# Hybrid layer: sparse attention, retention, gated convolution and dilated attention

A Trainium2 kernel in Tile, and a series of changes to it. Each change is traced through the code, then its result is given.

Projection weights arrive in chunks of 512 rows by DMA on the sync queue; `prep` splits each into a high part and a remainder, and TensorE accumulates three products per slice in PSUM. `project_both` runs the first two projections together, loads `xT` block by block, scales each block by the gain into `lhs`, and sums squares in `sqs[0]` so that `rstd` is known when the results are evacuated. Later projections carry attention, retention and convolution work as `extra` pieces between their chunks. PSUM's eight banks are shared by tags `mm` (three), `sc` (two), `tr` (two) and `o` (one). The scheduler derives waits from reads and writes in code order, and hands out slots per tag at the first write of a tile.

## The inputs

The reference program's inputs, by name, type and shape:

~~~text
x: float32 [1, 256, 2048]
ev_norm: float32 [1, 2048]
ev_w_in: float32 [1, 2048, 7704]
ev_w_out: float32 [1, 2048, 2048]
ev_ret_norm: float32 [1, 8, 128]
ev_nsa_q_norm: float32 [1, 128]
ev_nsa_k_norm: float32 [1, 3, 128]
ev_cmp_pos_k: float32 [1, 32, 128]
ev_cmp_pos_v: float32 [1, 32, 128]
ev_cmp_k_w1: float32 [1, 4096, 128]
ev_cmp_k_w2: float32 [1, 128, 128]
ev_cmp_v_w1: float32 [1, 4096, 128]
ev_cmp_v_w2: float32 [1, 128, 128]
od_norm: float32 [1, 2048]
od_w_in: float32 [1, 2048, 8192]
od_w_out: float32 [1, 1536, 2048]
od_dw_w: float32 [1, 31, 1024]
od_dw_b: float32 [1, 1024]
od_conv_norm_g: float32 [1, 1024]
od_conv_norm_b: float32 [1, 1024]
od_dil_q_norm: float32 [1, 128]
od_dil_k_norm: float32 [1, 128]
~~~

## The kernel

This version passes the check below. Parts that the changes do not touch are left out, as marked.

~~~python
import math
from contextlib import ExitStack
import ml_dtypes
import numpy as np
import concourse.bacc as bacc
import concourse.bass as bass
import concourse.tile as tile
from concourse import mybir
from concourse._compat import with_exitstack
from concourse.bass_utils import run_bass_kernel_spmd
F32 = mybir.dt.float32
F32R = mybir.dt.float32r
BF16 = mybir.dt.bfloat16
AF = mybir.ActivationFunctionType
ALU = mybir.AluOpType
AX = mybir.AxisListType
PSUM = bass.MemoryType.PSUM
D = 2048
S = 256
KT = D // 128
HD = 128
SCALE = HD ** -0.5
EPS = 1e-6
NEG = -1e30
N_CMP = 15
CMP_LEN = 32
CMP_STRIDE = 16
CONV_K = 31
PAD = CONV_K - 1
DILS = (1, 4, 16)
MMB = 3
WARM = 38
HPO = 2000
EV_WIDE = [(5120, 5632), (5632, 6144), (6144, 6656), (4608, 5120),
           (0, 512), (1024, 1536), (2048, 2560), (512, 1024), (1536, 2048), (2560, 3072),
           (6680, 7192), (7192, 7704), (3072, 3584), (3584, 4096)]
EV_NARROW = (6656, 6680, 4096, 4608)
NARROW = 268
PACKS = {
    "pa": (("ident", 128), ("posk", 32), ("posv", 32), ("kng", 3), ("qng", 1), ("anyv", 2), ("w2k", 128), ("w2v", 128)),
    "pb": (("cosT", 256), ("sinT", 256), ("od_norm", 16), ("dww", 248), ("dwb", 8), ("dqg", 1), ("dkg", 1),
           ("cng", 8), ("cnb", 8)),
    "pm": (("cmpmask", 256), ("cmask", 256), ("dmsk", 768)),
}
OD_WIDE = [(1024, 1536), (0, 512), (1536, 2048), (512, 1024),
# ... lines 46 to 48 left out
def hybrid_kernel(ctx: ExitStack, tc: tile.TileContext, a: dict, out: bass.AP):
    nc = tc.nc
    pool = lambda name, bufs=1, **kw: ctx.enter_context(tc.tile_pool(name=name, bufs=bufs, **kw))
    const = pool("const")
    xtp = pool("xt", 4)
    wp = pool("w", 5)
    hp = pool("h", 17)
    pp = pool("probs", 2)
    sp = pool("scratch", 1)
    st = pool("stats", 2)
    ps = pool("psum", 1, space=PSUM)
    def row_bcast(src, n):
        return bass.AP(tensor=src.tensor, offset=src.offset, ap=[[0, 128], [1, n]])
    small = {}
    def load_pack(name, after=None):
        t = const.tile([128, sum(n for _, n in PACKS[name])], BF16 if name == "pm" else F32, name=name)
        if after is not None:
            nc.gpsimd.tensor_copy(t[:, 0:1], after)
        nc.sync.dma_start(t, a[name])
        o = 0
        for key, n in PACKS[name]:
            small[key] = t[:, o:o + n]
            o += n
    def prep(src, n, cut=None, half=None):
        with tc.high_priority(offset=HPO):
            parts = []
            for hf in range(2):
                raw = wp.tile([128, 2, 512], F32, name="raw", tag="raw")
                wh = wp.tile([128, 2, 512], F32R, name="wh", tag="wh")
                wl = wp.tile([128, 2, 512], F32R, name="wl", tag="wl")
                if cut:
                    for k in range(2):
                        nc.sync.dma_start(raw[:, k, :n], src[:, 2 * hf + k, :])
                        cut(2 * hf + k)
                else:
                    nc.sync.dma_start(raw[:, :, :n], src[:, 2 * hf:2 * hf + 2, :])
                    if half:
                        half(hf)
                for k in ((0, 1), (1, 2)) if cut else ((0, 2),):
                    k = slice(*k)
                    r = raw[:, k, :n]
                    nc.scalar.copy(wh[:, k, :n], r)
                    nc.vector.tensor_sub(wl[:, k, :n], r, wh[:, k, :n].bitcast(F32))
                parts.append((wh, wl))
        return parts
    def project(src, n, lhs, evac, korder=None, lazy=None, extra=None, cut=None,
                flip=False):
        nch = src.shape[0]
        acc = [ps.tile([128, 512], F32, name=f"mm{t}", tag="mm", bufs=MMB) for t in range(2)]
        order = korder or list(range(nch))
        for i, c in enumerate(order):
            if lazy:
                lazy(c)
            parts = prep(src[c], n, cut=(lambda k: cut(c, k)) if cut and i < 3 else None)
            xh, xl = lhs[c]
            for hf in range(2):
                wh, wl = parts[hf]
                for t in range(2):
                    for j in range(2):
                        for k in range(2):
                            kk = 2 * hf + k
                            first = i == 0 and kk == 0
                            last = i == nch - 1 and kk == 3
                            if flip:
                                cs = slice((2 * t + j) * 128, (2 * t + j) * 128 + 128)
                                o = acc[t][:, j * S:j * S + S]
                                kw = dict(skip_group_check=True)
                                nc.tensor.matmul(o, wh[:, k, cs], xh[:, kk, :], start=first and j == 0, stop=False, **kw)
                                nc.tensor.matmul(o, wl[:, k, cs], xh[:, kk, :], start=False, stop=False, **kw)
                                nc.tensor.matmul(o, wh[:, k, cs], xl[:, kk, :], start=False, stop=last, **kw)
                            elif j == 0:
                                ts = slice(t * 128, t * 128 + 128)
                                o = acc[t][:, :n]
                                nc.tensor.matmul(o, xh[:, kk, ts], wh[:, k, :n], start=first, stop=False)
                                nc.tensor.matmul(o, xh[:, kk, ts], wl[:, k, :n], start=False, stop=False)
                                nc.tensor.matmul(o, xl[:, kk, ts], wh[:, k, :n], start=False, stop=last)
                        if flip == "fine" and i == nch - 1 and hf == 1:
                            with tc.high_priority(offset=HPO):
                                evac(2 * t + j, acc[t][:, j * S:j * S + S])
                    if flip != "fine" and i == nch - 1 and hf == 1:
                        with tc.high_priority(offset=HPO):
                            evac(t, acc[t])
            for f in (extra or {}).get(i, ()):
                f()
    mhalf = const.tile([128, 16], F32, name="mhalf")
    nc.gpsimd.memset(mhalf, -0.5)
    warm = const.tile([128, 16], F32, name="warm")
    with tc.high_priority(offset=2 * HPO):
        nc.scalar.activation(warm, mhalf, AF.Copy)
    nc.gpsimd.tensor_copy(mhalf, warm)
    heat = const.tile([128, 128], BF16, name="heat")
    with tc.high_priority(offset=2 * HPO):
        nc.vector.memset(heat, 0.0)
        cold = ps.tile([128, 512], F32, name="cold", tag="o")
        for i in range(WARM):
            nc.tensor.matmul(cold[:, :128], heat, heat, start=True, stop=True)
    def rsqrt(ss, n, width, name):
        ms = st.tile([128, 16], F32, name=name + "m", tag="ms")
        rs = st.tile([128, 16], F32, name=name, tag="rs", bufs=4)
        nc.gpsimd.tensor_scalar(ms[:, :n], ss, 1.0 / width, EPS, op0=ALU.mult, op1=ALU.add)
        nc.gpsimd.tensor_tensor(rs[:, :n], ms[:, :n], mhalf[:, :n], op=ALU.pow)
        return rs[:, :n]
    ones = const.tile([128, 1], F32, name="ones")
    nc.gpsimd.memset(ones, 1.0)
    evn = const.tile([128, KT], F32, name="evn")
    xT = const.tile([128, KT, S], F32, name="xT")
    sqs = [None]
    def norm_block(b, gain, first=False):
        xh = xtp.tile([128, 4, S], F32R, name="xh", tag="xh")
        xl = xtp.tile([128, 4, S], F32R, name="xl", tag="xl")
        for k in range(4):
            x, g = xT[:, 4 * b + k, :], gain[:, 4 * b + k:4 * b + k + 1]
            if first and k == 0:
                nc.vector.tensor_scalar(xh[:, k, :], x, g, None, op0=ALU.mult)
            else:
                nc.scalar.activation(xh[:, k, :], x, AF.Copy, scale=g)
            nc.vector.scalar_tensor_tensor(xl[:, k, :], x, g, xh[:, k, :].bitcast(F32),
                                           op0=ALU.mult, op1=ALU.subtract)
        return xh, xl
    def square_block(b):
        if b == 0:
            sqs[0] = hp.tile([128, S], F32, name="sqs", tag="h")
        sq = hp.tile([128, 4, S], F32, name="sqb", tag="h")
        nc.scalar.activation(sq, xT[:, 4 * b:4 * b + 4, :], AF.Square)
        nc.vector.tensor_add(sq[:, 0:2, :], sq[:, 0:2, :], sq[:, 2:4, :])
        if b == 0:
            nc.vector.tensor_add(sqs[0], sq[:, 0, :], sq[:, 1, :])
        else:
            nc.vector.tensor_add(sq[:, 0, :], sq[:, 0, :], sq[:, 1, :])
            nc.vector.tensor_add(sqs[0], sqs[0], sq[:, 0, :])
    def token_squares(tot):
        pt = ps.tile([128, 512], F32, name="tr", tag="tr", bufs=2)
        for t in range(2):
            nc.tensor.matmul(pt[:, t:t + 1], tot[:, t * 128:(t + 1) * 128], ones, start=True, stop=True)
        return pt[:, :2]
    def token_rstd(tot, name):
        ms = st.tile([128, 16], F32, name=name + "m", tag="ms")
        nc.vector.tensor_scalar(ms[:, :2], tot, 1.0 / D, EPS, op0=ALU.mult, op1=ALU.add)
        r = const.tile([128, 2], F32, name=name)
        nc.gpsimd.tensor_tensor(r, ms[:, :2], mhalf[:, :2], op=ALU.pow)
        return r
    ones128 = const.tile([128, 128], F32, name="ones128")
    nc.gpsimd.memset(ones128, 1.0)
    def token_row(r, name):
        dg = sp.tile([128, 1024], F32, name="sq", tag="sq")
        for t in range(2):
            nc.vector.tensor_scalar(dg[:, t * 128:(t + 1) * 128], ident, r[:, t:t + 1], None, op0=ALU.mult)
        pt = ps.tile([128, 512], F32, name="tr", tag="tr", bufs=2)
        nc.tensor.matmul(pt[:, :S], ones128, dg[:, :S], start=True, stop=True)
        row = const.tile([128, S], F32, name=name)
        nc.scalar.copy(row, pt[:, :S])
        return row
    lhs = []
    with tc.high_priority(offset=4 * HPO):
        nc.scalar.dma_start(evn, a["ev_norm"])
    def load_x(b, k0=0, k1=4):
        nc.sync.dma_start(xT[:, 4 * b + k0:4 * b + k1, :], a["xT"][:, 4 * b + k0:4 * b + k1, :])
    def project_both(srcs, accs, evacs):
        nch = srcs[0].shape[0]
        for c in range(nch):
            for q in range(2):
                begin = c == 0 and q == 0
                parts = prep(srcs[q][c], 512, cut=(lambda k: load_x(0, k, k + 1)) if begin else None,
                             half=(lambda hf: load_x(c, 2 * hf, 2 * hf + 2)) if c and q == 0 else None)
                with tc.high_priority(offset=HPO):
                    if begin:
                        lhs.append(norm_block(0, evn, first=True))
                    elif q == 0:
                        lhs.append(norm_block(c, evn))
                if q == 0 and c == nch - 1:
                    square_block(c)
                xh, xl = lhs[c]
                for hf in range(2):
                    if q == 0 and c == nch - 1 and hf == 1:
                        rstd.append(token_rstd(token_squares(sqs[0]), "rstd1"))
                    wh, wl = parts[hf]
                    for t, k in [(t, k) for k in range(2) for t in range(2)] if begin else \
                            [(t, k) for t in range(2) for k in range(2)]:
                        kk = 2 * hf + k
                        last = c == nch - 1 and kk == 3
                        ts = slice(t * 128, t * 128 + 128)
                        o = accs[q][t]
                        nc.tensor.matmul(o, xh[:, kk, ts], wh[:, k, :], start=c == 0 and kk == 0, stop=False)
                        nc.tensor.matmul(o, xh[:, kk, ts], wl[:, k, :], start=False, stop=False)
                        nc.tensor.matmul(o, xl[:, kk, ts], wh[:, k, :], start=False, stop=last)
                        if last:
                            with tc.high_priority(offset=HPO):
                                evacs[q](t, o)
                if q == 0 and c < nch - 1:
                    square_block(c)
    def htile(name):
        return hp.tile([128, 2, 512], F32, name=name, tag="h")
    def evac_to(dst, n=512, off=0, rs=None):
        def f(t, p):
            r = rs if rs is not None else rstd[0]
            nc.scalar.activation(dst[:, t, off:off + n], p[:, :n], AF.Copy, scale=r[:, t:t + 1])
        return f
    def head_norm(view, nh, name):
        sq = sp.tile([128, 1024], F32, name="sq", tag="sq")
        sqv = sq[:, :2 * nh * 128].rearrange("p (t h d) -> p t h d", t=2, h=nh)
        nc.scalar.activation(sqv, view, AF.Square)
        ss = st.tile([128, 16], F32, name=name + "ss", tag="ss")
        nc.vector.reduce_sum(ss[:, :2 * nh], sq[:, :2 * nh * 128].rearrange("p (g d) -> p g d", d=128), axis=AX.X)
        rs = rsqrt(ss[:, :2 * nh], 2 * nh, HD, name + "rs")
        rb = rs.rearrange("p (t h) -> p t h", t=2).unsqueeze(3).to_broadcast([128, 2, nh, 128])
        nc.vector.tensor_mul(view, view, rb)
    def trans_tile():
        return ps.tile([128, 512], F32, name="tr", tag="tr", bufs=2)
    def transpose4(blocks):
        pt = trans_tile()
        for i, b in enumerate(blocks):
            nc.tensor.transpose(pt[:, i * 128:(i + 1) * 128], b, ident)
        return pt
    ew, ewn = a["ew"], a["ewn"]
    rstd = []
    hkv = htile("hkv")
    hs = [htile(f"hs{i}") for i in range(2)]
    both = ps.tile([128, 1024], F32, name="both", tag="sc")
    project_both(ew, ([ps.tile([128, 512], F32, name=f"mm{t}", tag="mm", bufs=MMB) for t in range(2)],
                      [both[:, :512], both[:, 512:]]), (evac_to(hkv), evac_to(hs[0])))
    load_pack("pa")
    load_pack("pm", rstd[0][:, 0:1])
    load_pack("pb", rstd[0][:, 0:1])
    ident, cmpmask, cmask = small["ident"], small["cmpmask"], small["cmask"].rearrange("p (a k) -> p a k", a=2)
    posk = small["posk"]
    posv = small["posv"]
    kng = small["kng"]
    tT = hp.tile([128, 4, S], F32, name="tT", tag="h")
    for i in range(2):
        pt = transpose4([hkv[:, t, (2 * i + g) * 128:(2 * i + g + 1) * 128] for g in range(2) for t in range(2)])
        nc.vector.tensor_copy(tT[:, 2 * i:2 * i + 2, :].rearrange("p a b -> p (a b)"), pt)
    blks = []
    for i, pos in enumerate((posk, posv)):
        blk = hp.tile([128, CMP_LEN, 2 * N_CMP], F32, name=f"blk{i}", tag="h")
        for g in range(2):
            src = tT[:, 2 * i + g, :]
            win = bass.AP(tensor=src.tensor, offset=src.offset,
                          ap=[list(src.ap[0]), [1, CMP_LEN], [CMP_STRIDE, N_CMP]])
            nc.vector.tensor_tensor(blk[:, :, g * N_CMP:(g + 1) * N_CMP], win,
                                    pos.unsqueeze(2).to_broadcast([128, CMP_LEN, N_CMP]), op=ALU.add)
        for c in range(2):
            b = hp.tile([128, 16, 64], F32R, name=f"bhl{i}{c}", tag="h")
            nc.gpsimd.memset(b.bitcast(F32), 0.0)
            v = blk[:, 16 * c:16 * c + 16, :]
            nc.scalar.copy(b[:, :, 0:30], v)
            nc.vector.tensor_sub(b[:, :, 32:62], v, b[:, :, 0:30].bitcast(F32))
            blks.append(b)
    kcT = const.tile([128, 2, 2, 16], F32R, name="kcT")
    vcmp = const.tile([128, 2, 128], F32R, name="vcmp")
    nc.gpsimd.memset(kcT.bitcast(F32), 0.0)
    hid = [None]
    def compress(i, c):
        def f():
            parts = prep(a["w1k" if i == 0 else "w1v"][c], 512)
            if c == 0:
                hid[0] = ps.tile([128, 512], F32, name="cmph", tag="o")
            b = blks[2 * i + c]
            o = hid[0][:64, :128]
            for j in range(16):
                k, cs = (j // 4) % 2, slice(128 * (j % 4), 128 * (j % 4) + 128)
                for w in parts[j // 8]:
                    nc.tensor.matmul(o, b[:, j, :], w[:, k, cs], start=(c == 0 and j == 0 and w is parts[0][0]),
                                     stop=(c == 1 and j == 15 and w is parts[1][1]))
            if c == 1:
                hidden(o, "gk" if i == 0 else "gv")
        return f
    hold = {}
    def hidden(o, name):
        lo = st.tile([32, 128], F32, name=name + "l", tag="hidl", bufs=1)
        gk = st.tile([32, 128], F32, name=name, bufs=1)
        nc.scalar.copy(lo, o[32:64, :])
        nc.vector.tensor_add(gk, o[0:32, :], lo)
        nc.scalar.activation(gk, gk, AF.Gelu_apprx_tanh)
        hold[name] = gk
    def turn(name):
        pt = trans_tile()
        nc.tensor.transpose(pt[:, :30], hold[name][:30], ident[:30, :30])
        return pt
    def k_turned():
        pt = turn("gk")
        gT = hold["gkT"] = st.tile([128, 32], F32, name="gkT", bufs=1)
        nc.vector.tensor_copy(gT[:, :30], pt[:, :30])
    def k_normed():
        pk = ps.tile([128, 1024], F32, name="cmpk", tag="sc")
        nc.tensor.matmul(pk[:30, :128], hold["gkT"][:, :30], w2k, start=True, stop=True)
        kc = hold["kc"] = st.tile([32, 128], F32, name="kc", bufs=1)
        nc.vector.tensor_copy(kc[:30], pk[:30, :128])
        scr = sp.tile([128, 1024], F32, name="sq", tag="sq")
        ss = st.tile([128, 16], F32, name="kcss", tag="ss")
        nc.scalar.activation(scr[:30, :128], kc[:30], AF.Square, accum_out=ss[:30, 0:1])
        ms = st.tile([128, 16], F32, name="kcms", tag="ms")
        rs = st.tile([128, 16], F32, name="kcrs", tag="rs", bufs=4)
        nc.gpsimd.tensor_scalar(ms[:30, :1], ss[:30, :1], 1.0 / HD, EPS, op0=ALU.mult, op1=ALU.add)
        nc.gpsimd.tensor_tensor(rs[:30, :1], ms[:30, :1], mhalf[:30, :1], op=ALU.pow)
        nc.vector.tensor_scalar(kc[:30], kc[:30], rs[:30, :1], None, op0=ALU.mult)
    def k_done():
        pt = trans_tile()
        nc.tensor.transpose(pt[:, :30], hold["kc"][:30], ident[:30, :30])
        pv = pt[:, :30].rearrange("p (g n) -> p g n", g=2)
        nc.scalar.activation(kcT[:, :, 0, :N_CMP], pv, AF.Copy, scale=kng[:, 0:1])
        nc.vector.scalar_tensor_tensor(kcT[:, :, 1, :N_CMP], pv, kng[:, 0:1], kcT[:, :, 0, :N_CMP].bitcast(F32),
                                       op0=ALU.mult, op1=ALU.subtract)
    def v_turned():
        pt = turn("gv")
        gv4 = hold["gv4"] = hp.tile([128, 2, 4, 32], F32, name="gv4", tag="h")
        nc.gpsimd.memset(gv4, 0.0)
        for g in range(2):
            nc.vector.tensor_copy(gv4[:, g, :, :N_CMP],
                                  pt[:, g * N_CMP:(g + 1) * N_CMP].unsqueeze(1).to_broadcast([128, 4, N_CMP]))
    def v_done():
        pv = ps.tile([128, 512], F32, name="cmpv", tag="o")
        for g in range(2):
            nc.tensor.matmul(pv[:, g * 128:(g + 1) * 128], hold["gv4"][:, g, :, :].rearrange("p a b -> p (a b)"), w2v,
                             start=True, stop=True)
        vf = vcmp.rearrange("p g e -> p (g e)")
        nc.scalar.copy(vf, pv[:, :256])
        nc.vector.tensor_sub(vf[32:64], pv[32:64, :256], vf[32:64].bitcast(F32))
# ... lines 366 to 369 left out
    kh = hp.tile([128, 2, 512], F32R, name="kh", tag="h")
    kl = hp.tile([128, 2, 512], F32R, name="kl", tag="h")
    vh = hp.tile([128, 2, 2, 256], F32R, name="vh", tag="h")
    vl = hp.tile([128, 2, 2, 256], F32R, name="vl", tag="h")
    def split(hi, lo, src, g=None):
        if g is None:
            nc.scalar.copy(hi, src)
            nc.vector.tensor_sub(lo, src, hi.bitcast(F32))
        else:
            nc.scalar.activation(hi, src, AF.Copy, scale=g)
            nc.vector.scalar_tensor_tensor(lo, src, g, hi.bitcast(F32), op0=ALU.mult, op1=ALU.subtract)
    for br in range(2):
        h = hs[br]
# ... lines 383 to 386 left out
        for g in range(2):
            pt = trans_tile()
            for t in range(2):
                nc.tensor.transpose(pt[:, t * 128:(t + 1) * 128], h[:, t, g * 128:(g + 1) * 128], ident)
            kv = lambda x: x[:, g, :].rearrange("p (t b k) -> p t b k", t=2, b=2)[:, :, br, :]
            split(kv(kh), kv(kl), pt[:, :256].rearrange("p (t k) -> p t k", t=2), kng[:, 1 + br:2 + br])
    gates = const.tile([128, 2, 24], F32, name="gates")
    qh, ql = [], []
    for i in range(2):
        h = htile(f"nq{i}")
        if i == 0:
            def evac_gates(t, p, h=h):
                nc.scalar.activation(gates[:, t, :], p[:, :24], AF.Sigmoid, scale=rstd[0][:, t:t + 1])
                nc.scalar.activation(h[:, t, :244], p[:, 24:NARROW], AF.Copy, scale=rstd[0][:, t:t + 1])
            project(ewn[0], NARROW, lhs, evac_gates,
                    extra={0: [k_turned, compress(1, 1)], 1: [k_normed], 2: [k_done, v_turned], 3: [v_done]})
            nc.vector.tensor_mul(gates[:, :, 0:8], gates[:, :, 0:8], anyv.unsqueeze(2).to_broadcast([128, 2, 8]))
            project(ewn[1], NARROW, lhs, evac_to(h, NARROW, 244))
        else:
            project(ew[3], 512, lhs, evac_to(h))
        head_norm(h.rearrange("p t (h d) -> p t h d", d=128), 4, f"qn{i}")
        qh.append(hp.tile([128, 4, S], F32R, name=f"qh{i}", tag="h"))
        ql.append(hp.tile([128, 4, S], F32R, name=f"ql{i}", tag="h"))
# ... lines 410 to 413 left out
    pc = ps.tile([128, 1024], F32, name="pcs", tag="sc")
# ... lines 415 to 421 left out
    pcs = sp.tile([128, 1024], F32, name="pc", tag="sq")
    pcsv = pcs[:, :512].rearrange("p (a n) -> p a n", n=32)
    low = pcs[:, 512:768].rearrange("p (a n) -> p a n", n=16)
    nc.vector.tensor_tensor(low, pcv[:, :, 16:32], cmpmask.rearrange("p (a n) -> p a n", n=16), op=ALU.add)
    nc.gpsimd.memset(pcsv[:, :, 16:32], 0.0)
    pcw = pcsv[:, :, 0:16]
    nc.vector.tensor_tensor(pcw, pcv[:, :, 0:16], low, op=ALU.add)
    cm = st.tile([128, 16], F32, name="cm")
    nc.vector.reduce_max(cm, pcw, axis=AX.X)
    nc.vector.tensor_tensor(pcw, pcw, cm.unsqueeze(2).to_broadcast([128, 16, 16]), op=ALU.subtract)
    nc.scalar.activation(pcw, pcw, AF.Exp, scale=SCALE)
    csum = st.tile([128, 16], F32, name="csum")
    nc.vector.reduce_sum(csum, pcsv[:, :, :N_CMP], axis=AX.X)
    nc.vector.reciprocal(csum, csum)
    nc.vector.tensor_mul(csum.rearrange("p (t h) -> p t h", t=2), csum.rearrange("p (t h) -> p t h", t=2),
                         gates[:, :, 0:8])
    nc.vector.tensor_mul(pcw, pcw, csum.unsqueeze(2).to_broadcast([128, 16, 16]))
    pch = hp.tile([128, 4, 128], F32R, name="pch", tag="h")
    pcl = hp.tile([128, 4, 128], F32R, name="pcl", tag="h")
    pt = transpose4([pcs[:, i * 128:(i + 1) * 128] for i in range(4)])
    split(pch.rearrange("p a b -> p (a b)"), pcl.rearrange("p a b -> p (a b)"), pt)
    pst = [hp.tile([128, 4, 2, 128], F32R, name=f"pst{g}", tag="h") for g in range(2)]
    for h in range(8):
        g, r = h // 4, slice(32 * (h % 4), 32 * (h % 4) + 32)
        for n, src in enumerate((pch, pch, pcl)):
            v = src[r].rearrange("p (t g) k -> p t g k", t=2)[:, :, g, :]
            (nc.vector.tensor_copy if n else nc.scalar.copy)(pst[g][32 * n:32 * n + 32, h % 4], v)
    COMBOS = [(0, 0, 0), (0, 0, 1), (1, 0, 0), (1, 0, 1), (1, 1, 0), (1, 1, 1)]
    def nsa_head(h, pTh, pTl):
        g, j, e = h // 4, h % 4, h % 2
        sc = ps.tile([128, 1024], F32, name="sc", tag="sc")
# ... lines 453 to 458 left out
        nm = st.tile([128, 4], F32, name="nm", bufs=3)
        p = pp.tile([128, 768], F32, name="p", tag="p")
        sm = st.tile([128, 4], F32, name="sm", bufs=3)
        cut = lambda x, b: (x[:, 512 + b * 128:640 + b * 128].unsqueeze(1),
                            x[:, :512].rearrange("p (t b k) -> p t b k", t=2, b=2)[:, :, b, :])
        for b in range(2):
            for t in range(2):
                nc.vector.tensor_tensor_reduce(out=cut(p, b)[t], in0=cut(sc, b)[t], in1=cmask[:, 1 - t:, :], scale=1.0,
                                               scalar=NEG, op0=ALU.add, op1=ALU.max,
                                               accum_out=nm[:, 2 * t + b:2 * t + b + 1])
        nc.vector.tensor_scalar(nm, nm, -SCALE, None, op0=ALU.mult)
        for b in range(2):
            for t in range(2):
                i = 2 * t + b
                nc.scalar.activation(cut(p, b)[t], cut(p, b)[t], AF.Exp, bias=nm[:, i:i + 1], scale=SCALE,
                                     accum_out=sm[:, i:i + 1])
        nc.vector.reciprocal(sm, sm)
        gv_ = gates[:, :, 8:24].rearrange("p t (b h) -> p t b h", b=2)[:, :, :, h]
        nc.vector.tensor_mul(sm.rearrange("p (t b) -> p t b", t=2), sm.rearrange("p (t b) -> p t b", t=2), gv_)
        for b in range(2):
            for t in range(2):
                nc.vector.tensor_scalar(cut(p, b)[t], cut(p, b)[t], sm[:, 2 * t + b:2 * t + b + 1], None, op0=ALU.mult)
        for c0, blocks in ((2, (0, 1, 2, 3)), (0, (4, 5))):
            pt = trans_tile()
# ... lines 483 to 505 left out
    def nsa_piece(h):
        def f():
            if h % 4 == 0:
                no.append(hp.tile([128, 4, S], F32, name=f"no{h // 4}", tag="h"))
            if h % 2 == 0:
                for n in ("h", "l"):
                    npt[n] = pp.tile([128, 6, 2, 128], F32R, name="pT" + n, tag="pT")
            nsa_head(h, npt["h"], npt["l"])
            if h % 2:
                po = ps.tile([128, 512], F32, name="po", tag="o")
                nsa_pair(h - 1, npt["h"], npt["l"], po)
                e = h % 4
                nc.scalar.copy(no[h // 4][:, e - 1:e + 1, :].rearrange("p a b -> p (a b)"), po)
        return f
    pieces = [nsa_piece(h) for h in range(8)]
    def take(chunks):
        return {c: [pieces.pop(0)] for c in chunks if pieces}
    rrow = token_row(rstd[0], "rrow")
    cosR = small["cosT"]
    sinR = small["sinT"]
    nc.gpsimd.tensor_mul(cosR, cosR, rrow)
    nc.gpsimd.tensor_mul(sinR, sinR, rrow)
    def evac_rotary(T):
        rot = hp.tile([128, 4, S], F32, name="rot", tag="h")
        def f(b, p):
            hs = slice(2 * b, 2 * b + 2)
            pv = p.rearrange("p (h s) -> p h s", h=2)
            cb, sb = (x.unsqueeze(1).to_broadcast([128, 2, S]) for x in (cosR, sinR))
            nc.scalar.copy(rot[0:64, hs, :], pv[64:128])
            nc.scalar.copy(rot[64:128, hs, :], pv[0:64])
            nc.vector.tensor_tensor(T[:, hs, :], pv, cb, op=ALU.mult)
            nc.gpsimd.tensor_tensor(rot[:, hs, :], rot[:, hs, :], sb, op=ALU.mult)
            nc.gpsimd.tensor_add(T[:, hs, :], T[:, hs, :], rot[:, hs, :])
        return f
    ros = []
    def ret_piece(hf, h, rqT, rkT, v, dm, gr, hold):
        def f():
            sc = ps.tile([128, 1024], F32, name="rsc", tag="sc")
            nc.tensor.matmul(sc[:, :256], rkT[:, h, :128], rqT[:, h, :], start=True, stop=True)
            nc.tensor.matmul(sc[:, 256:384], rkT[:, h, 128:], rqT[:, h, 128:], start=True, stop=True)
            sT = pp.tile([128, 768], F32, name="sT", tag="p")
            nc.vector.tensor_mul(sT[:, :256], sc[:, :256], dm[:, h, :])
            nc.vector.tensor_mul(sT[:, 256:384], sc[:, 256:384], dm[:, h, :128])
            if h == 0:
                ros.append(htile(f"ro{hf}"))
            if h % 2 == 0:
                hold[0] = ps.tile([128, 512], F32, name="rpo", tag="o")
# ... lines 553 to 565 left out
    for hf in range(2):
        qk = []
        for i in range(2):
            T = hp.tile([128, 4, S], F32, name=f"rT{i}_{hf}", tag="h")
            qk.append(T)
            project(ew[4 + 3 * hf + i], 512, lhs, evac_rotary(T), extra=take((1,3)), flip=True)
        v = htile(f"rv{hf}")
        project(ew[6 + 3 * hf], 512, lhs, evac_to(v), extra=take((1,3)))
        dm = hp.tile([128, 4, S], F32, name=f"dm{hf}", tag="h")
        nc.sync.dma_start(dm, a["dmask"][:, 4 * hf:4 * hf + 4, :])
        gr = hp.tile([128, 512], F32, name=f"gret{hf}", tag="h")
# ... lines 577 to 579 left out
    def mix_block(src):
        xh = xtp.tile([128, 4, S], F32R, name="xh", tag="xh")
        xl = xtp.tile([128, 4, S], F32R, name="xl", tag="xl")
        for j in range(2):
            pt = transpose4([src[:, t, (2 * j + k) * 128:(2 * j + k + 1) * 128] for k in range(2) for t in range(2)])
            hv = xh[:, 2 * j:2 * j + 2, :].rearrange("p a b -> p (a b)")
            nc.scalar.copy(hv, pt)
            nc.vector.tensor_sub(xl[:, 2 * j:2 * j + 2, :].rearrange("p a b -> p (a b)"), pt, hv.bitcast(F32))
        return xh, xl
    def gated(src, dst, row):
        z = hp.tile([128, 4, S], F32, name="z", tag="h")
        xh = xtp.tile([128, 4, S], F32R, name="xh", tag="xh")
        xl = xtp.tile([128, 4, S], F32R, name="xl", tag="xl")
        def f(t, p):
            hs = slice(2 * t, 2 * t + 2)
            times_row(z[:, hs, :], p, row)
            nc.scalar.activation(z[:, hs, :], z[:, hs, :], AF.Silu)
            nc.vector.tensor_mul(z[:, hs, :], z[:, hs, :], dst[:, hs, :])
            split(xh[:, hs, :], xl[:, hs, :], z[:, hs, :])
        project(src, 512, lhs, f, extra=take(range(4)), flip=True)
        return xh, xl
    def times_row(dst, p, row):
        nc.vector.tensor_tensor(dst, p.rearrange("p (k s) -> p k s", k=2),
                                row.unsqueeze(1).to_broadcast([128, 2, S]), op=ALU.mult)
    mix = [gated(ew[10 + i], no[i], rrow) for i in range(2)]
    for i in range(2):
        z = htile(f"z{i}")
        def evac_z(t, p, z=z, o=ros[i]):
            nc.scalar.activation(z[:, t, :], p, AF.Silu, scale=rstd[0][:, t:t + 1])
            nc.vector.tensor_mul(o[:, t, :], o[:, t, :], z[:, t, :])
        project(ew[12 + i], 512, lhs, evac_z, extra=take(range(4)))
        mix.append(mix_block(ros[i]))
    lhs = mix
    odn = small["od_norm"]
    def residual(k0, k1, p):
        sl = xT[:, k0:k1, :].rearrange("p k s -> p (k s)")
        nc.vector.tensor_add(sl, p, sl)
    nxt = []
    for n in range(4):
        project(a["ewo"][n], 512, lhs, lambda t, p, n=n: residual(4 * n + 2 * t, 4 * n + 2 * t + 2, p), flip=True)
        with tc.high_priority(offset=HPO):
            nxt.append(norm_block(n, odn))
        square_block(n)
    lhs = nxt
    rstd2 = token_rstd(token_squares(sqs[0]), "rstd2")
    ow = a["ow"]
    dww = small["dww"].rearrange("p (c k) -> p c k", c=8)
# ... lines 627 to 634 left out
    def conv(ct, k0, k1):
        src, dst = apad[ct // 4][:, ct % 4, :], acc[ct // 4][:, ct % 4, :]
        w, b = dww[:, ct, :], dwb[:, ct:ct + 1]
        if ct % 4 < 3:
            if ct % 4 == 0 and k0 == 0:
                cps[0] = ps.tile([128, 1024], F32, name="cps", tag="sc")
# ... lines 641 to 649 left out
        for k in range(k0, k1):
# ... lines 651 to 653 left out
            tap = sp.tile([128, S], F32, name="tap", tag="tap", bufs=4)
# ... lines 655 to 662 left out
        def piece(i):
            def f():
                for s_ in steps[i * len(steps) // 16:(i + 1) * len(steps) // 16]:
                    conv(*s_)
                conv(4 * hf + 3, 2 * i, min(2 * i + 2, CONV_K))
            return f
        return [piece(i) for i in range(16)]
    apad, acc = [], []
    for hf in range(2):
        sg = hp.tile([128, 4, S], F32, name=f"sg{hf}", tag="h")
        au = hp.tile([128, 4, S], F32, name=f"au{hf}", tag="h")
        ap_ = pp.tile([128, 4, S + PAD], F32, name=f"apad{hf}", tag="pT")
        nc.gpsimd.memset(ap_[:, :, :PAD], 0.0)
        def evac_g(t, p, sg=sg):
            v = sg[:, 2 * t:2 * t + 2, :]
            times_row(v, p, rrow2)
            nc.scalar.activation(v, v, AF.Sigmoid)
        def evac_u(t, p, sg=sg, au=au, ap_=ap_):
            hs = slice(2 * t, 2 * t + 2)
            times_row(au[:, hs, :], p, rrow2)
            nc.gpsimd.tensor_mul(ap_[:, hs, PAD:], au[:, hs, :], sg[:, hs, :])
# ... lines 684 to 686 left out
        acc.append(hp.tile([128, 4, S], F32, name=f"acc{hf}", tag="h"))
        pieces += conv_pieces(hf)
    def channel_sum(a0, a1):
        t = hp.tile([128, 4, S], F32, name="chsum", tag="h")
        nc.gpsimd.tensor_add(t, a0, a1)
        nc.gpsimd.tensor_add(t[:, 0:2, :], t[:, 0:2, :], t[:, 2:4, :])
        nc.gpsimd.tensor_add(t[:, 0, :], t[:, 0, :], t[:, 1, :])
        return t[:, 0, :]
    def conv_norm():
        tot = channel_sum(*acc)
        pt = ps.tile([128, 512], F32, name="tr", tag="tr", bufs=2)
        nc.tensor.matmul(pt[:, :S], ones128, tot, start=True, stop=True)
        mean = hp.tile([128, S], F32, name="mean", tag="h")
        nc.scalar.mul(mean, pt[:, :S], 1.0 / 1024)
        sq = []
        for c in acc:
            nc.vector.tensor_tensor(c, c, mean.unsqueeze(1).to_broadcast([128, 4, S]), op=ALU.subtract)
            q = hp.tile([128, 4, S], F32, name="csq", tag="h")
# ... lines 705 to 707 left out
        pt = ps.tile([128, 512], F32, name="tr", tag="tr", bufs=2)
        for t in range(2):
            nc.tensor.matmul(pt[:, t:t + 1], tot[:, t * 128:(t + 1) * 128], ones, start=True, stop=True)
        ms = st.tile([128, 16], F32, name="lnm", tag="ms")
        nc.vector.tensor_scalar(ms[:, :2], pt[:, :2], 1.0 / 1024, EPS, op0=ALU.mult, op1=ALU.add)
        r = st.tile([128, 2], F32, name="lnr")
# ... lines 714 to 722 left out
    for p_ in range(3):
        for i in range(2):
# ... lines 725 to 727 left out
            T = hp.tile([128, 4, S], F32, name=f"dT{i}{p_}", tag="h")
# ... lines 729 to 738 left out
    do = hp.tile([128, 4, S], F32, name="do", tag="h")
    def dil_unit(j, t, po, osl):
        nk = t + 1
        w = 128 * nk
        sc = ps.tile([128, 1024], F32, name="dsc", tag="sc")
# ... lines 744 to 746 left out
        nm = st.tile([128, 4], F32, name="dnm", bufs=3)
        p = pp.tile([128, 768], F32, name="dp", tag="p")
# ... lines 749 to 756 left out
        pT = pp.tile([128, 768], F32, name="dpT", tag="pT")
# ... lines 758 to 768 left out
    def dil_piece(j, t):
        def f():
            if t == 0:
                dpo[0] = ps.tile([128, 512], F32, name="dpo", tag="o")
            dil_unit(j, t, dpo[0], t * 128)
            if t:
                nc.scalar.copy(do[:, j, :], dpo[0][:, :S])
        return f
# ... lines 777 to 780 left out
    def evac_out(n, w):
        def f(t, p):
            k = 4 * n + w * t
            residual(k, k + w, p)
            nc.sync.dma_start(out[:, k:k + w, :], xT[:, k:k + w, :])
        return f
# ... lines 787 to 820 left out
def kernel(**inp):
    i = {k: np.asarray(v) for k, v in inp.items()}
    A = np.ascontiguousarray
    def groups(w, cols):
        kt = w.shape[0] // 512
        w4 = w.reshape(kt, 4, 128, w.shape[1])
        return A(np.stack([w4[:, :, :, lo:hi].transpose(0, 2, 1, 3) for lo, hi in cols]))
# ... lines 828 to 860 left out
    for name, v in arr.items():
        arrays[f"in_{name}"] = v
        aps[name] = nc.dram_tensor(f"in_{name}", v.shape, mybir.dt.from_np(v.dtype), kind="ExternalInput").ap()
    out = nc.dram_tensor("out_0", (128, KT, S), F32, kind="ExternalOutput").ap()
# ... lines 865 to 869 left out
~~~

## The check

Each version is built for the chip and then run in the instruction-level simulator with its race detector on. The run must end, and the outputs must be finite and agree with the reference within bounds. A version can fail by a data race (a PSUM bank conflict among them), a semaphore race, a deadlock, NaN or inf, wrong values, a read of memory that it has not written, or a refusal by the build. The simulator fills memory that was never written with NaN and refuses most reads of bytes that still belong to an earlier tile. Tile gives a tile its slot at its first write; tiles of one tag take their slots in the order in which the code first writes them, while other ready work may be reordered; a deadlock over slots is found when the kernel is built.

## Change 1, to the kernel above

~~~diff
--- before.py
+++ after.py
@@ -60,10 +60,8 @@
     def row_bcast(src, n):
         return bass.AP(tensor=src.tensor, offset=src.offset, ap=[[0, 128], [1, n]])
     small = {}
-    def load_pack(name, after=None):
+    def load_pack(name):
         t = const.tile([128, sum(n for _, n in PACKS[name])], BF16 if name == "pm" else F32, name=name)
-        if after is not None:
-            nc.gpsimd.tensor_copy(t[:, 0:1], after)
         nc.sync.dma_start(t, a[name])
         o = 0
         for key, n in PACKS[name]:
@@ -267,8 +265,8 @@
     project_both(ew, ([ps.tile([128, 512], F32, name=f"mm{t}", tag="mm", bufs=MMB) for t in range(2)],
                       [both[:, :512], both[:, 512:]]), (evac_to(hkv), evac_to(hs[0])))
     load_pack("pa")
-    load_pack("pm", rstd[0][:, 0:1])
-    load_pack("pb", rstd[0][:, 0:1])
+    load_pack("pm")
+    load_pack("pb")
     ident, cmpmask, cmask = small["ident"], small["cmpmask"], small["cmask"].rearrange("p (a k) -> p a k", a=2)
     posk = small["posk"]
     posv = small["posv"]
~~~

The change drops the `after` argument of `load_pack`, so packs `pm` and `pb` are loaded without the preceding one-column `nc.gpsimd.tensor_copy` from `rstd[0]`. Two things are to be checked: whether the `dma_start` of each pack alone writes every column that its `small` views later read, and whether no other instruction relies on those loads coming after `rstd[0]`.

`t` has `sum(n for _, n in PACKS[name])` columns: 256 + 256 + 768 = 1,280 for `pm`, and 802 for `pb`. `nc.sync.dma_start(t, a[name])` names the whole tile as destination, column 0 included. The loop then cuts `t[:, o:o + n]` slices whose widths add up to the same total. Every column behind a `small` view is therefore written by the DMA. The removed copy wrote only `t[:, 0:1]`, which the DMA overwrote afterwards.

The copy read `rstd[0]` and so held the DMA back through a write-after-write dependency. Consumers get their order from their own operands. `nc.gpsimd.tensor_mul(cosR, cosR, rrow)` waits for the load that wrote `cosT`, and takes the row factor from `rrow`, which `token_row(rstd[0], "rrow")` produces. `evac_to` reads `rstd[0]` directly.

Both packs are tiles of `const` under their own names, so an early DMA lands on bytes that no other tile is using. The loads may come before or after `rstd[0]` with the same values.

Verdict: it passes the check.

Result: the version passed the check.

## Change 2, on top of change 1

~~~diff
--- before.py
+++ after.py
@@ -213,12 +213,8 @@
                         lhs.append(norm_block(0, evn, first=True))
                     elif q == 0:
                         lhs.append(norm_block(c, evn))
-                if q == 0 and c == nch - 1:
-                    square_block(c)
                 xh, xl = lhs[c]
                 for hf in range(2):
-                    if q == 0 and c == nch - 1 and hf == 1:
-                        rstd.append(token_rstd(token_squares(sqs[0]), "rstd1"))
                     wh, wl = parts[hf]
                     for t, k in [(t, k) for k in range(2) for t in range(2)] if begin else \
                             [(t, k) for t in range(2) for k in range(2)]:
@@ -234,6 +230,9 @@
                                 evacs[q](t, o)
                 if q == 0 and c < nch - 1:
                     square_block(c)
+                elif c == nch - 2:
+                    square_block(c + 1)
+                    rstd.append(token_rstd(token_squares(sqs[0]), "rstd1"))
     def htile(name):
         return hp.tile([128, 2, 512], F32, name=name, tag="h")
     def evac_to(dst, n=512, off=0, rs=None):
~~~

The change moves the last chunk's `square_block` and the `token_rstd` call from the final iteration of `project_both` to the end of the `q == 1` pass at `c == nch - 2`. Two things are to be checked: whether `load_x` has filled block `c + 1` of `xT` before `square_block(c + 1)` reads it, and whether `rstd` holds exactly one entry before `evac_to` reads `rstd[0]`.

Block 3 of `xT` is loaded by `load_x(c, 2 * hf, 2 * hf + 2)`, which `prep` calls through `half` when `c and q == 0`. The 2,048 rows make four chunks, so this happens in pass `c` = 3, `q` = 0. The moved `square_block(c + 1)` stands under `elif c == nch - 2`. At `c` = 2 the `q` = 0 pass takes the first branch, so the moved call is traced at `c` = 2, `q` = 1, one pass before the load.

There `nc.scalar.activation(sq, xT[:, 4 * b:4 * b + 4, :], AF.Square)` runs with `b` = 3 and reads rows 12 to 15. The loads traced so far cover rows 0 to 11. The read has no write to wait for, and the later DMA is ordered behind it as a write after a read. It reads 4 × 256 floats per partition that nothing has written.

`rstd` gets its one entry at `c` = 2, and `evacs[q](t, o)` runs under `last` at `c` = 3, so the list itself is in order. On a chip, stale bytes would spoil `rstd[0]` and every result scaled by it.

Verdict: it reads memory that it has not written, or goes out of bounds.

Result: the version read memory that it had not written, or went out of bounds.

~~~text
RuntimeError: Attempt to read data for sbuf tensor xT_128 (id: 11) accessed memory that's uninitialized
~~~

## Change 3, on top of change 1

~~~diff
--- before.py
+++ after.py
@@ -67,7 +67,7 @@
         for key, n in PACKS[name]:
             small[key] = t[:, o:o + n]
             o += n
-    def prep(src, n, cut=None, half=None):
+    def prep(src, n, cut=None):
         with tc.high_priority(offset=HPO):
             parts = []
             for hf in range(2):
@@ -80,8 +80,6 @@
                         cut(2 * hf + k)
                 else:
                     nc.sync.dma_start(raw[:, :, :n], src[:, 2 * hf:2 * hf + 2, :])
-                    if half:
-                        half(hf)
                 for k in ((0, 1), (1, 2)) if cut else ((0, 2),):
                     k = slice(*k)
                     r = raw[:, k, :n]
@@ -206,19 +204,16 @@
         for c in range(nch):
             for q in range(2):
                 begin = c == 0 and q == 0
-                parts = prep(srcs[q][c], 512, cut=(lambda k: load_x(0, k, k + 1)) if begin else None,
-                             half=(lambda hf: load_x(c, 2 * hf, 2 * hf + 2)) if c and q == 0 else None)
+                parts = prep(srcs[q][c], 512, cut=(lambda k: load_x(0, k, k + 1)) if begin else None)
                 with tc.high_priority(offset=HPO):
                     if begin:
                         lhs.append(norm_block(0, evn, first=True))
                     elif q == 0:
                         lhs.append(norm_block(c, evn))
-                if q == 0 and c == nch - 1:
-                    square_block(c)
+                if q == 1 and c < nch - 1:
+                    load_x(c + 1)
                 xh, xl = lhs[c]
                 for hf in range(2):
-                    if q == 0 and c == nch - 1 and hf == 1:
-                        rstd.append(token_rstd(token_squares(sqs[0]), "rstd1"))
                     wh, wl = parts[hf]
                     for t, k in [(t, k) for k in range(2) for t in range(2)] if begin else \
                             [(t, k) for t in range(2) for k in range(2)]:
@@ -234,6 +229,9 @@
                                 evacs[q](t, o)
                 if q == 0 and c < nch - 1:
                     square_block(c)
+                elif c == nch - 2:
+                    square_block(c + 1)
+                    rstd.append(token_rstd(token_squares(sqs[0]), "rstd1"))
     def htile(name):
         return hp.tile([128, 2, 512], F32, name=name, tag="h")
     def evac_to(dst, n=512, off=0, rs=None):
~~~

The change replaces the half-block `xT` loads inside `prep` with a whole-block `load_x(c + 1)` one chunk earlier, and moves the last `square_block` and `token_rstd` to chunk `nch - 2`. Two things are to be checked: whether every block of `xT` is loaded before `norm_block` and `square_block` read it, and whether `sqs[0]` covers each block exactly once when `token_squares` reads it.

Block 0 of `xT` comes from `cut`, which calls `load_x(0, k, k + 1)` for `k` from 0 to 3 in the first `prep`. The line `load_x(c + 1)` runs in the `q == 1` passes with `c` = 0, 1 and 2, and its defaults `k0=0, k1=4` bring blocks 1, 2 and 3 whole. `norm_block(c, evn)` for each of them is traced in the following `q == 0` pass. For the moved call, `load_x(3)` stands before the matmul loop of pass `c` = 2, `q` = 1, and `square_block(c + 1)` after it. Each reader is later in code than its load, so it waits for that DMA.

`square_block(0)` creates `sqs[0]` and writes it with `nc.vector.tensor_add(sqs[0], sq[:, 0, :], sq[:, 1, :])`. Blocks 1 and 2 are added at the ends of their `q == 0` passes, and block 3 under `elif c == nch - 2`. The guard `c < nch - 1` excludes a second addition at `c` = 3.

`token_squares(sqs[0])` follows those four contributions on the next line. The single `rstd` entry exists before `evac_to` is called at `c` = 3.

Verdict: it passes the check.

Result: the version passed the check.

## Change 4, to the kernel above

~~~diff
--- before.py
+++ after.py
@@ -158,25 +158,19 @@
         xl = xtp.tile([128, 4, S], F32R, name="xl", tag="xl")
         for k in range(4):
             x, g = xT[:, 4 * b + k, :], gain[:, 4 * b + k:4 * b + k + 1]
-            if first and k == 0:
-                nc.vector.tensor_scalar(xh[:, k, :], x, g, None, op0=ALU.mult)
-            else:
-                nc.scalar.activation(xh[:, k, :], x, AF.Copy, scale=g)
+            nc.scalar.activation(xh[:, k, :], x, AF.Copy, scale=g)
             nc.vector.scalar_tensor_tensor(xl[:, k, :], x, g, xh[:, k, :].bitcast(F32),
                                            op0=ALU.mult, op1=ALU.subtract)
         return xh, xl
     def square_block(b):
         if b == 0:
-            sqs[0] = hp.tile([128, S], F32, name="sqs", tag="h")
+            sqs[0] = hp.tile([128, 4, S], F32, name="sqs", tag="h")
         sq = hp.tile([128, 4, S], F32, name="sqb", tag="h")
         nc.scalar.activation(sq, xT[:, 4 * b:4 * b + 4, :], AF.Square)
-        nc.vector.tensor_add(sq[:, 0:2, :], sq[:, 0:2, :], sq[:, 2:4, :])
-        if b == 0:
-            nc.vector.tensor_add(sqs[0], sq[:, 0, :], sq[:, 1, :])
-        else:
-            nc.vector.tensor_add(sq[:, 0, :], sq[:, 0, :], sq[:, 1, :])
-            nc.vector.tensor_add(sqs[0], sqs[0], sq[:, 0, :])
-    def token_squares(tot):
+        nc.vector.reduce_sum(sqs[0][:, b, :], sq.rearrange("p k s -> p s k"), axis=AX.X)
+    def token_squares(xs):
+        tot = sp.tile([128, 1024], F32, name="sq", tag="sq")
+        nc.vector.reduce_sum(tot[:, :S], xs.rearrange("p b s -> p s b"), axis=AX.X)
         pt = ps.tile([128, 512], F32, name="tr", tag="tr", bufs=2)
         for t in range(2):
             nc.tensor.matmul(pt[:, t:t + 1], tot[:, t * 128:(t + 1) * 128], ones, start=True, stop=True)
~~~

The change scales every `xh` slice on the scalar engine, and keeps each block's sum of squares in its own row of a larger `sqs`, which `token_squares` reduces into `tot`. Two things are to be checked: whether all four rows of `sqs[0]` are written before `token_squares` reduces them, and whether `tot` can take the single slot of tag `sq` at both calls without a circular wait.

`square_block(b)` now ends in `nc.vector.reduce_sum(sqs[0][:, b, :], sq.rearrange("p k s -> p s k"), axis=AX.X)`, which folds four values into each of 256 sums and fills row `b`. `project_both` calls it for blocks 0, 1 and 2 at the ends of the `q == 0` passes and for block 3 before the `hf` loop of the last chunk. `token_squares` runs inside that loop at `hf == 1`. Later, `for n in range(4)` fills the rows of a new tile before `rstd2`. Both reductions read four written rows.

`tot` holds the one `sq` slot of `scratch` from its `reduce_sum` to two matmuls into `pt`. These need `ones` and one of two `tr` slots. Earlier holders such as `dg`, the `sq` of `head_norm` and `pcs` end at a matmul, a `reduce_sum` and transposes that precede the second call. The first `tot` is written before any of them, and none of them needs a result of the second, so the waits point backwards and form no circle.

The larger `sqs` is 4,096 bytes, as large as `tT` in the same tag. `AF.Copy` with `scale=g` gives the product that `tensor_scalar` gave.

Verdict: it passes the check.

Result: the version passed the check.

## Change 5, on top of change 1

~~~diff
--- before.py
+++ after.py
@@ -234,6 +234,9 @@
                                 evacs[q](t, o)
                 if q == 0 and c < nch - 1:
                     square_block(c)
+                elif c == nch - 2:
+                    square_block(c + 1)
+                    rstd.append(token_rstd(token_squares(sqs[0]), "rstd1"))
     def htile(name):
         return hp.tile([128, 2, 512], F32, name=name, tag="h")
     def evac_to(dst, n=512, off=0, rs=None):
~~~

The change adds a `square_block(c + 1)` and a `token_rstd` append after the `q == 1` pass of chunk `nch - 2`, keeping the existing calls in the last chunk. Two things are to be checked: whether block `c + 1` of `xT` is loaded before the added `square_block` reads it, and whether `rstd[0]` comes from an `sqs[0]` that counts every block exactly once.

`load_x(c, 2 * hf, 2 * hf + 2)` is called through `half` only in passes with `c and q == 0`. With four chunks, block 3 of `xT` is loaded while `prep` is traced for `c` = 3, `q` = 0. The added branch `elif c == nch - 2` is reached at `c` = 2, `q` = 1, because `q` = 0 takes the branch above it. Its `square_block(c + 1)` squares `xT[:, 12:16, :]`. By then the loads have written rows 0 to 3, 4 to 7 and 8 to 11. Dependencies follow code order, so the read waits for nothing, the DMA of rows 12 to 15 is placed after it, and the activation takes in unwritten bytes.

`rstd[0]` is now the entry appended in that branch. Its `sqs[0]` has added blocks 0 to 3 once each, the fourth from those bytes.

The kept calls are redundant: at `c` = 3 block 3 is added again, and `rstd[1]` counts it twice, but no printed line reads `rstd[1]`. They come a pass later, so the read in the added branch is met first. On a chip `rstd[0]`, which `evac_to` uses, would be built from stale bytes.

Verdict: it reads memory that it has not written, or goes out of bounds.

Result: the version read memory that it had not written, or went out of bounds.

~~~text
RuntimeError: Attempt to read data for sbuf tensor xT_128 (id: 11) accessed memory that's uninitialized
~~~
